# A change to a kernel

A Trainium2 kernel in raw Bass. Each change is traced through the code before it is run; then its result is given, and at the end why.

## The inputs

From the reference program:

~~~python
D_MODEL = 1024
BATCH = 1
SEQ = 256
DEPTH = 2
GRID_W = 64
D_GROUP = 256
N_GROUPS = 4
D_MIX = N_GROUPS * D_GROUP
HEAD_DIM = 64
CONV_A_WIDTH = 31
CONV_B_WIDTH = 3
SWA_Q_HEADS = D_GROUP // HEAD_DIM
SWA_KV_HEADS = 2
SWA_WINDOW = 128
SWA_BLOCK = 128
NA_HEADS = D_GROUP // HEAD_DIM
NA_KH_MAX = 8
NA_KW = 16
ROPE_THETA = 10000.0
EPS = 1e-6
NEG_INF = -1e30
SPLIT_SIZES = (
    D_GROUP, D_GROUP, D_GROUP,
    D_GROUP, D_GROUP, D_GROUP, D_GROUP,
    SWA_Q_HEADS * HEAD_DIM, SWA_KV_HEADS * HEAD_DIM,
    SWA_KV_HEADS * HEAD_DIM, D_GROUP,
    NA_HEADS * HEAD_DIM, NA_HEADS * HEAD_DIM,
    NA_HEADS * HEAD_DIM, D_GROUP,
)
D_IN = sum(SPLIT_SIZES)
D_MIX_2 = D_MODEL
FOX_WIDTH = D_MIX_2 // 4
DIL_WIDTH = D_MIX_2 // 4
HGRN_WIDTH = D_MIX_2 // 2
FOX_HEADS = FOX_WIDTH // HEAD_DIM
DIL_HEADS = DIL_WIDTH // HEAD_DIM
HGRN_EXPAND = 128
HGRN_HEADS = HGRN_WIDTH // HGRN_EXPAND
HGRN_VDIM = HGRN_WIDTH // HGRN_HEADS
HGRN_FDIM = HGRN_HEADS * HGRN_EXPAND
def setup_inputs(seed=0):
    out = dict(first_inputs(seed))
    for name, value in second_inputs(seed + 1).items():
        if name != "x":
            out[name + "_2"] = value
    return out
def setup_inputs(seed=0):
    import zlib
    import numpy as np
    out = dict(_drawn_inputs(seed))
    spreads = {}
    factors = {'conv_a_b': 4.641,
     'ln_a_g': 3.039,
     'ln_a_b': 8.0,
     'swa_sink': 8.0,
     'na_rpb': 5.955,
     'ffn1_norm_2': 4.644,
     'mix_norm_2': 4.104,
     'hgrn_lower_bounds_2': 31.968,
     'hgrn_out_norm_2': 22.678,
     'ffn2_norm_2': 5.581,
     'final_norm_2': 8.283}
    for name, (base, spread) in spreads.items():
        noise = np.random.default_rng([zlib.crc32(name.encode()), seed]).standard_normal(out[name].shape)
        drawn = base * np.exp(spread * noise) if base else spread * noise
        out[name] = jnp.asarray(drawn.astype(out[name].dtype))
    for name, factor in factors.items():
        out[name] = (out[name] * factor).astype(out[name].dtype)
    return out
~~~

## The kernel

This version passes the check below. Parts that the changes do not touch are left out, as marked.

~~~python
from contextlib import ExitStack
import numpy as np
import concourse.bass as bass
from concourse import mybir
F32 = mybir.dt.float32
F32R = mybir.dt.float32r
I32 = mybir.dt.int32
U8 = mybir.dt.uint8
ACT = mybir.ActivationFunctionType
ALU = mybir.AluOpType
X = mybir.AxisListType.X
P = 128
D = 1024
S = 256
KT = D // P
NT = S // P
DEPTH = 2
G = 256
HD = 64
NH = 4
# ... lines 21 to 23 left out
GRID_W = 64
# ... lines 25 to 30 left out
RING = 3
EPS = 1e-6
# ... lines 33 to 35 left out
LN_SPLIT = 2.0 ** -60
# ... lines 37 to 47 left out
NPROJ = 14
# ... lines 49 to 58 left out
CHUNKS = [4, 4, 4, 5, 5, 5, 5, 5, 4]
# ... lines 60 to 75 left out
NORMS = DEPTH + 3 * DEPTH
GAINS = NORMS + 2
# ... lines 78 to 81 left out
LAST_ORDER = [0, 2, 1, 3]
A_CW, A_CB, A_LG, A_LB, A_BW, A_ROWS = 0, 62, 64, 66, 68, 74
B_HN, B_LB, B_ROWS = 0, 4, 8
B_A, B_L1M, B_C1, B_KS, B_ALL = 8, 12, 16, 20, 24
C_ID, C_ROT1, C_SWAP, C_ROT2, C_COS, C_SIN, C_SWA, C_FOX, C_DIL, C_FREQ, C_FXB, NCONST = (
    0, 128, 256, 384, 512, 768, 1024, 1536, 2048, 2560, 2562, 2574)
FXR = 16
FX_TMP, FX_HI, FX_SIGN, FX_ONE, FX_SCALE, FX_BIAS = 0, 1, 2, 3, 4, 8
# ... lines 90 to 96 stand in the diff
    c[:, C_ID:C_ID + P] = np.eye(P)
    for i in range(P):
        d = i % HD
        if d < HD // 2:
            c[i + HD // 2, C_ROT1 + i] = -1.0
        else:
            c[i - HD // 2, C_ROT1 + i] = 1.0
# ... lines 104 to 142 left out
def stacks_kernel(nc, a, out):
    with ExitStack() as ctx:
# ... lines 145 to 148 left out
        def sem(name):
            return ctx.enter_context(nc.semaphore(name))
# ... lines 151 to 160 left out
        xn = probs[:].rearrange("p t d -> p (t d)").rearrange("p (t d) -> p t d", t=NT)
# ... lines 162 to 170 left out
        cst = sb("cst", [P, NCONST])
        masks = sb("masks", [P, MASKS, P], U8)
        cos2 = sb("cos2", [P, S])
        sin2 = sb("sin2", [P, S])
        gain = pT
        rows = sb("rows", [P, 4, P])
# ... lines 177 to 180 left out
        sink_all = sb("sink_all", [P, DEPTH * NH])
# ... lines 182 to 186 left out
        ss, ms, rstd, rstd_2 = small[:, 0:2], small[:, 2:4], small[:, 4:6], small[:, 6:8]
        neg_max, row_sum, row_inv = small[:, 8:16], small[:, 16:24], small[:, 24:32]
        sink_e = small[:, 32:36]
        ss_2, ms_2 = small[:, 60:62], small[:, 62:64]
        hss, hms, hrs = small[:, 36:44], small[:, 44:52], small[:, 52:60]
        minus_half = sb("minus_half", [P, 8])
# ... lines 193 to 210 left out
        x_gain = wk[:, 2048:4096].rearrange("p (t d) -> p t d", t=NT)
# ... lines 212 to 214 left out
        ident = cst[:, C_ID:C_ID + P]
        rot1 = cst[:, C_ROT1:C_ROT1 + P]
        swap = cst[:, C_SWAP:C_SWAP + P]
        rot2 = cst[:, C_ROT2:C_ROT2 + P]
        padded = y_f[0:DEPTH * NH * RPB_ROWS, 0:2 * P].rearrange("n (a c) -> n a c", a=2)
        flip = rows[:, 3, :]
        pos_i = rows[:, 0:2, :].rearrange("p a b -> p (a b)").bitcast(I32)
# ... lines 222 to 226 left out
        shifted = nc.dram_tensor("rpb_shifted", (DEPTH * NH * RPB_ROWS, GRID_W, GRID_W), F32).ap()
        raw_in = [sem(f"raw_in{r}") for r in range(RING)]
        hi_ready = sem("hi_ready")
        lo_ready = sem("lo_ready")
        slot_done = sem("slot_done")
# ... lines 232 to 238 stand in the diff
        rpb_a, rpb_b, rpb_s = sem("rpb_a"), sem("rpb_b"), sem("rpb_s")
        gain_in = sem("gain_in")
        bias_in = sem("bias_in")
# ... lines 242 to 248 left out
        x_block = sem("x_block")
        x_gained = sem("x_gained")
# ... lines 251 to 254 left out
        ss_ready = sem("ss_ready")
        rstd_ready = sem("rstd_ready")
# ... lines 257 to 288 left out
        exp_ready = sem("exp_ready")
        xq_ready = sem("xq_ready")
# ... lines 291 to 297 stand in the diff
            return n if n < DEPTH else n + 1
        def rms_count(n):
# ... lines 300 to 311 left out
        def _(sp):
            def load(base, i, first, second):
                r = i % RING
                sp.wait_ge(lo_ready, base + i + 1)
                sp.sem_inc(sp_step, 1)
# ... lines 317 to 324 stand in the diff
                        dst = w_raw[:, i, :].rearrange("p (k c) -> p k c", k=KT)[:, k]
# ... lines 326 to 331 stand in the diff
                        :, bass.ds(l * (NH * RPB_ROWS) + (HORDER[s_] * RPB_ROWS + 7 - r), GRID_ROWS), :]
                    dst = na_bias[(r % 2) * GRID_W:(r % 2 + 1) * GRID_W, r // 2, s_, :]
                    sp.dma_start(dst.rearrange("p (a b) -> p a b", b=GRID_W), src).then_inc(bias_in, 16)
            def mixer(base, l, w_in, w_out, order, cols, wout):
                bias_at = 7 if l else 9
                for i, name in enumerate(order):
                    if base == 0 and i < 2:
                        continue
# ... lines 340 to 345 stand in the diff
                for j, g in enumerate(wout):
                    src = rows_of(w_out, l)
                    dst = w_raw[:, (NPROJ + j) % RING, :].rearrange("p (k c) -> p k c", k=2)
                    load(base, NPROJ + j, (dst[:, 0], src[:, 2 * g]), (dst[:, 1], src[:, 2 * g + 1]))
            def ffn(base, l, wg, wu, wd):
                def gate_up(b, i, col):
                    dst = w_raw[:, i % RING, :].rearrange("p (k c) -> p k c", k=KT)
                    load(b, i, (dst[:, :, 0:P], rows_of(wg, l)[:, :, bass.ds(col, P)]),
                         (dst[:, :, P:G], rows_of(wu, l)[:, :, bass.ds(col, P)]))
                def down(b, i, tile):
                    dst = w_raw[:, i % RING, :].rearrange("p (k c) -> p k c", k=2)
                    src = wd.rearrange("l (k p) c -> p l k c", p=P)[:, l]
                    load(b, i, (dst[:, 0:1], src[:, bass.ds(tile, 1)]), (dst[:, 1:2], src[:, bass.ds(tile + 1, 1)]))
                gate_up(base, 0, 0)
                gate_up(base, 1, P)
                with sp.Fori(0, FFN_TURNS) as j:
# ... lines 362 to 374 left out
                mixer(base + FFN, l, a["w_in_2"], a["w_out_2"], ORDER_2, COLS_2, WOUT_2)
                ffn(base + FFN + LAYER_1, l, a["ffn2_w_gate_2"], a["ffn2_w_up_2"], a["ffn2_w_down_2"])
# ... lines 377 to 386 stand in the diff
            def link(ins):
                links[0] += 1
                ins.then_inc(act_chain, 1)
                act.wait_ge(act_chain, links[0])
# ... lines 391 to 393 left out
            def round_hi(base, base3, i):
# ... lines 395 to 397 left out
                nc.scalar.activation(w_hi[:, r, :], w_raw[:, r, :], ACT.Copy).then_inc(hi_ready, 1)
            def square(t):
                nc.scalar.activation(xn[:, t, :], x[:, t, :], ACT.Square,
                                     accum_out=ss[:, t:t + 1]).then_inc(ss_ready, 1)
            def square_gained(t):
                act.wait_ge(ss_ready, (DEPTH + 1) * 2)
                act.wait_ge(x_gained, t + 1)
                nc.scalar.activation(xn[:, t, :], x_gain[:, t, :], ACT.Square,
                                     accum_out=ss_2[:, t:t + 1]).then_inc(ss_ready, 1)
            def normed_x(t):
                act.wait_ge(rstd_ready, DEPTH * 2 + t + 1)
                nc.scalar.activation(x[:, t, :], x_gain[:, t, :], ACT.Copy, scale=rstd[:, t:t + 1])
# ... lines 410 to 415 left out
            def norm(n, base, base3):
                round_h(n, (0, 1))
                for t in range(NT):
                    act.wait_ge(x_block, n * 4 + 3 + t)
                    square(t)
                round_hi(base, base3, RING - 1)
                round_h(n, (2, 3))
            def spread_rows(n):
                act.wait_ge(rb_written, n + 1)
                nc.scalar.activation(row_scale[:], big[:, 0, 0:S], ACT.Copy).then_inc(rb_ready, 1)
            def copy_out(base, i, p, q):
                act.wait_ge(slot_done, base + i + 4)
                for t in range(NT):
                    ins = nc.scalar.activation(proj[:, p, t * S:(t + 1) * S], pj[:, p % 2, t * S:(t + 1) * S], ACT.Copy,
                                               scale=rstd[:, t:t + 1])
                ins.then_inc(evacuated(q)[0], 1)
            def gate_tanh(p, g):
                act.wait_ge(gate_done, g + 1)
                nc.scalar.activation(tanh[:], proj[:, p, :], ACT.Tanh, scale=0.5).then_inc(tanh_ready, 1)
            def softmax_exp(un, u, has_sink, keys=S):
                act.wait_ge(probs_max, un + u + 1)
                c = 4 * (u % 2)
                for h in range(NH):
                    pr = probs[:, u % 2, h * S:h * S + keys]
                    ins = nc.scalar.activation(pr, pr, ACT.Exp, bias=neg_max[:, c + h:c + h + 1],
                                               accum_out=row_sum[:, c + h:c + h + 1])
# ... lines 442 to 444 left out
            def tap_products(l, k0, k1):
                act.wait_ge(conv_src, l + 1)
                for k in range(k0, k1):
                    c, j = POOL_TAPS[k + 1]
                    into_ring(l * PRODS + k, conv_in[:, c, j:j + S], parA_all[:, l, A_CW + 2 * j + c:A_CW + 2 * j + c + 1])
            def into_ring(n, src, w):
                if n >= PROD_RING:
                    act.wait_ge(prod_used, n - PROD_RING + 1)
                nc.scalar.activation(fz[:, n % PROD_RING, :], src, ACT.Copy, scale=w).then_inc(prod_full, 1)
            def inverse_copy(u, written):
                act.wait_ge(aux_written, written)
                nc.scalar.activation(inv_rows[:, u % 2, :], aux[:, 0:2 * P], ACT.Copy).then_inc(aux_read, 1)
            def second_key(l):
                act.wait_ge(aux_written, l * AUX_1 + 3)
                nc.scalar.activation(kc[:, 1, :], aux[:, 0:S], ACT.Copy).then_inc(aux_read, 1)
            def short_products(l):
                act.wait_ge(short_in, l + 1)
                for c in range(2):
                    w = [parA_all[:, l, A_BW + 2 * j + c:A_BW + 2 * j + c + 1] for j in range(TAPS_B)]
                    nc.scalar.activation(proj[:, ORDER_1.index("b_c"), c * S:(c + 1) * S], cb_in[:, c, 0:S], ACT.Copy,
                                         scale=w[0]).then_inc(short_first, 1)
                    for j in range(1, TAPS_B):
                        into_ring(l * PRODS + TAP_PRODS + 2 * c + j - 1, cb_in[:, c, j:j + S], w[j])
            def pt_copy(un, u, mx, keys=S):
                act.wait_ge(pt_written, un + u + 3)
                act.wait_ge(mix_written, mx + 1)
                dst, src = pT[:], big[:, 2:4, :].rearrange("p a b -> p (a b)")
                nc.scalar.activation(dst.rearrange("p (h k) -> p h k", k=S)[:, :, 0:keys],
                                     src.rearrange("p (h k) -> p h k", k=S)[:, :, 0:keys], ACT.Copy).then_inc(pt_read, 1)
# ... lines 474 to 483 stand in the diff
            def half_hi(i, half):
                c = slice(half * 1024, (half + 1) * 1024)
                act.wait_ge(w_half[2 * i + half], 16)
# ... lines 487 to 498 stand in the diff
            half_hi(0, 0)
            act.wait_ge(gT_ready, 1)
# ... lines 501 to 505 left out
            for t in range(NT):
                act.wait_ge(x_block, 3 + t)
                square(t)
# ... lines 509 to 514 left out
            def bounds_log():
                act.wait_ge(setup_dve, 2)
                nc.scalar.activation(parB_all[:, :, B_A:B_A + 4], parB_all[:, :, B_A:B_A + 4], ACT.Ln)
                nc.scalar.activation(parB_all[:, :, B_C1:B_C1 + 4], parB_all[:, :, B_C1:B_C1 + 4], ACT.Ln,
                                     scale=1.0 / LN_SPLIT)
                nc.scalar.activation(parB_all[:, :, B_L1M:B_L1M + 4], parB_all[:, :, B_L1M:B_L1M + 4],
                                     ACT.Ln).then_inc(setup_act, 1)
            for l in range(DEPTH):
                base, base3, un = l * LAYER_1, l * (LAYER_1 // RING), l * 4
                gates = 0
                for i, name in enumerate(ORDER_1):
                    if i == 7:
# ... lines 527 to 532 stand in the diff
                        gate_tanh(i, l * GATES_1 + gates)
                        gates += 1
                    if SC_1 + 1 <= i < SC_1 + 5:
# ... lines 536 to 546 stand in the diff
                    if i == 12:
                        short_products(l)
                round_hi(base, base3, NPROJ + RING)
# ... lines 550 to 554 left out
                nc.scalar.activation(tanh[:], conv_acc.rearrange("p c w -> p (c w)"), ACT.Tanh,
                                     scale=0.5).then_inc(ln_tanh, 1)
                for j in range(1, NWOUT - 1):
                    round_hi(base, base3, NPROJ + j + RING)
                norm(l + 1, base + LAYER_1, base3 + LAYER_1 // RING)
# ... lines 560 to 565 left out
            def ffn(n, base, base3, fb):
                def cross_copy(b, i, parity):
                    act.wait_ge(slot_done, b + i + 4)
                    nc.scalar.activation(tmp_cross[parity].rearrange("p (c s) -> p c s", s=S),
                                         wide[:, 2 * parity:2 * parity + 2, S:2 * S], ACT.Copy).then_inc(cross_ready, 1)
# ... lines 571 to 592 left out
            for l in range(DEPTH):
# ... lines 594 to 634 left out
                def query_tanh():
                    act.wait_ge(gate_done, l * GATES_2 + DEPTH * GATES_1 + 1)
                    for q, buf in ((2, tanh), (3, y_f)):
                        act.wait_ge(*evacuated(mq + q))
                        nc.scalar.activation(buf[:], proj[:, q, :], ACT.Tanh, scale=0.5).then_inc(tanh_ready, 1)
                def bound_log():
                    nc.scalar.activation(bound, bound, ACT.Ln, bias=1.0).then_inc(soft_ready, 1)
                def fox_hi():
                    act.wait_ge(ffc_ready, l + 1)
                    nc.scalar.activation(fox_r, ffz, ACT.Copy, scale=1.0 / SCALE).then_inc(fxhi_ready, 1)
                def fox_factors():
                    act.wait_ge(fxv_ready, l + 1)
                    for h in range(NH):
                        nc.scalar.activation(fox_l[:, h, :], fox_r.bitcast(F32), ACT.Identity,
                                             scale=fxb[:, FX_SCALE + h:FX_SCALE + h + 1],
# ... lines 650 to 662 left out
                def head_copy(t):
# ... lines 664 to 666 left out
                    nc.scalar.activation(rev[:, c], aux, ACT.Square).then_inc(ho_copied, 1)
                    act.wait_ge(ho_copied, l * NT + t + 1)
                    act.sem_inc(aux_read, 1)
                for i, name in enumerate(ORDER_2):
# ... lines 671 to 702 left out
                    if LV_2 <= i <= LV_2 - 1 + LEVELS:
# ... lines 704 to 707 left out
                for jj in range(NWOUT - 1):
                    round_hi(mb, mb3, NPROJ + jj + RING)
                    if jj == 0 and l == DEPTH - 1:
                        act.wait_ge(mix_written, l * 4 + 8 + 5)
                        load_gain(GAINS - 1)
                norm(l * 3 + 4, mb + LAYER_1, mb3 + LAYER_1 // RING)
                spread_rows(l * 3 + 4)
                ffn(l * 3 + DEPTH + 2, mb + LAYER_1, mb3 + LAYER_1 // RING, l * (2 * FT) + FT)
# ... lines 716 to 724 stand in the diff
            def link(ins):
                links[0] += 1
                ins.then_inc(dve_chain, 1)
                dve.wait_ge(dve_chain, links[0])
# ... lines 729 to 737 left out
            def split_y(src, kt, cols, ready, count):
                hi = y_hi[:, kt:kt + 2, cols] if src.shape[1] == 2 else y_hi[:, kt, cols]
                lo = y_lo[:, kt:kt + 2, cols] if src.shape[1] == 2 else y_lo[:, kt, cols]
# ... lines 741 to 752 stand in the diff
                    for kt in (2 * pair, 2 * pair + 1):
                        v.scalar_tensor_tensor(out=h_lo[:, kt, :], in0=x_turned(kt), scalar=gain_of(n, kt),
                                               in1=h_hi[:, kt, :].bitcast(F32), op0=ALU.mult,
                                               op1=ALU.subtract).then_inc(h_ready, 1)
            def add_to_x(section, b, sem_, count, factor):
                dve.wait_ge(sem_, count)
                xs = x[:, b % 2, (b // 2) * 512:(b // 2 + 1) * 512]
                v.scalar_tensor_tensor(out=xs, in0=big[:, b, :], scalar=factor, in1=xs,
                                       op0=ALU.mult, op1=ALU.add).then_inc(x_block, 1)
            def gained(t):
                v.tensor_tensor(x_gain[:, t, :], x[:, t, :], gain[:], ALU.mult).then_inc(x_gained, 1)
            def section_end(section, base, slots, factor, split):
# ... lines 765 to 771 left out
                if n == DEPTH:
                    dve.wait_ge(gain_in, 16)
                    dve.wait_ge(x_block, n * 4 + 4)
# ... lines 775 to 777 left out
                if n == DEPTH:
                    dve.wait_ge(rstd_ready, rms_count(n) * 2 + 2)
# ... lines 780 to 808 left out
            def finish(un, u, has_sink):
# ... lines 810 to 814 left out
                dve.sem_inc(inv_ready, 1)
            def rotate(n, q, cos, sin, width, out):
# ... lines 817 to 825 left out
                v.tensor_tensor(out, out, tmp[:, 0:w], ALU.add).then_inc(qk_ready, 1)
            dve.sem_inc(lo_ready, 3)
            dve.sem_inc(sc_read, 1)
            dve.sem_inc(mix_read, 1)
            dve.sem_inc(gate_done, 1)
            dve.sem_inc(prod_ready, 2)
            dve.sem_inc(xq_ready, 1)
# ... lines 833 to 837 left out
            for half in range(2):
                dve.wait_ge(x_in[half], 16)
                dve.sem_inc(x_block, 2)
# ... lines 841 to 844 left out
            dve.sem_inc(aux_read, 1)
# ... lines 846 to 885 left out
            def bounds_logs():
# ... lines 887 to 892 left out
                v.tensor_scalar(parB_all[:, :, B_KS:B_KS + 4], l1m, LN_HALF, None, ALU.add).then_inc(setup_dve, 1)
# ... lines 894 to 898 left out
            for l in range(DEPTH):
# ... lines 900 to 906 left out
                def taps(j0, j1):
                    for j in range(j0, j1):
                        w = parA_all[:, l, A_CW + 2 * j:A_CW + 2 * j + 1]
                        src = conv_in[:, 0, j:j + S]
# ... lines 911 to 934 left out
                for i, name in enumerate(ORDER_1):
# ... lines 936 to 967 left out
                    if i in DVE_TAPS_AT:
                        done = sum(n for at, n in DVE_TAPS_AT.items() if at < i)
                        taps(done, done + DVE_TAPS_AT[i])
                        if done + DVE_TAPS_AT[i] == DVE_TAPS:
                            dve.sem_inc(conv_part, 1)
# ... lines 973 to 980 left out
                    if name in ("a_v", "c_z", "d_z", "b_z", "a_z"):
                        dve.wait_ge(tanh_ready, l * GATES_1 + gates + 1)
                        gates += 1
                        if name == "a_v":
                            v.scalar_tensor_tensor(out=conv_in[:, :, PAD_A:PAD_A + S], in0=tanh[:].rearrange(two, s=S),
                                                   scalar=1.0, in1=proj[:, ix["a_u"], :].rearrange(two, s=S),
                                                   op0=ALU.add, op1=ALU.mult).then_inc(gate_done, 1)
                            dve.wait_ge(gate_done, l * GATES_1 + gates + 1)
                            dve.sem_inc(conv_src, 1)
                        else:
                            v.scalar_tensor_tensor(out=proj[:, i, :], in0=tanh[:], scalar=1.0, in1=proj[:, i, :],
                                                   op0=ALU.add, op1=ALU.mult).then_inc(gate_done, 1)
# ... lines 993 to 995 left out
                    if l == 0 and i == 2:
                        dve.wait_ge(table_in, TABLES)
                        for k in range(DEPTH):
                            for s_, h in enumerate(HORDER):
# ... lines 1000 to 1007 stand in the diff
                split_y(y_f[:].rearrange(two, s=S), 2, slice(0, S), yb_ready, l + 1)
                n = step_aux()
                dve.wait_ge(aux_written, n + 1)
                for c in range(2):
                    ins = v.tensor_scalar(conv_acc[:, c], aux[:, c * S:(c + 1) * S], parA_all[:, l, A_LG + c:A_LG + c + 1],
                                          parA_all[:, l, A_LB + c:A_LB + c + 1], ALU.mult, ALU.add)
# ... lines 1014 to 1016 left out
                dve.sem_inc(ln_ready, 1)
# ... lines 1018 to 1020 left out
                link(v.scalar_tensor_tensor(out=ca, in0=tanh[:], scalar=1.0, in1=ca, op0=ALU.add, op1=ALU.mult))
                link(v.scalar_tensor_tensor(out=y_f[:], in0=ca, scalar=0.25, in1=proj[:, ix["a_z"], :],
                                            op0=ALU.mult, op1=ALU.mult))
                split_y(y_f[:].rearrange(two, s=S), 0, slice(0, S), ya_ready, l + 1)
# ... lines 1025 to 1027 left out
            def ffn(n, base, pb, last, between=None):
                def evacuate(pb_, g, turn, parity):
# ... lines 1030 to 1032 left out
                    v.tensor_tensor(both, wide[:, 2 * parity:2 * parity + 2, 0:S],
                                    tmp_cross[parity].rearrange(view, s=S), ALU.add).then_inc(pj_read[parity], 1)
# ... lines 1035 to 1037 left out
                def activation(pb_, g, parity):
                    dve.wait_ge(silu_ready, pb_ + g + 1)
                    yv = y_f[:, parity * S:(parity + 1) * S]
                    link(v.tensor_tensor(yv, tmp_act[parity][:, 0:S], tmp_act[parity][:, S:2 * S], ALU.mult))
                    hi, lo = y_hi[:, g % 4, :], y_lo[:, g % 4, :]
                    link(v.tensor_copy(hi, yv))
                    v.tensor_tensor(lo, yv, hi.bitcast(F32), ALU.subtract).then_inc(prod_ready, 1)
# ... lines 1045 to 1071 left out
            for l in range(DEPTH):
# ... lines 1073 to 1083 left out
                def aux_in(what):
                    dve.wait_ge(aux_written, ax2 + AUX_IX_2[what] + 1)
                    dve.sem_inc(dve_step, 1)
# ... lines 1087 to 1126 left out
                def take_sums():
                    v.copy_predicated(at_in[:, 0], spread_mask(UPPER), at_x[:])
                    aux_in("flip")
                    v.copy_predicated(at_in[:, 1], spread_mask(UPPER), by_head[:, :, ::-1]).then_inc(aux_read, 1)
                    aux_in("cross")
                    v.tensor_copy(at_x[:].rearrange("p h t -> p (h t)"), aux).then_inc(aux_read, 1)
# ... lines 1133 to 1144 left out
                def first_four():
# ... lines 1146 to 1153 left out
                    dve.sem_inc(ff_ready, 1)
# ... lines 1155 to 1159 left out
                    v.scalar_tensor_tensor(out=ex, in0=kk, scalar=0.0, in1=xq, op0=ALU.max,
                                           op1=ALU.add).then_inc(soft_used, 1)
                    dve.wait_ge(fflog_ready, l + 1)
                    v.tensor_tensor_scan(ffz, ffs, ffm, 0.0, ALU.mult, ALU.add).then_inc(ffc_ready, 1)
# ... lines 1164 to 1170 left out
                    for g, (q, buf) in enumerate(((2, tanh), (3, y_f))):
                        dve.wait_ge(tanh_ready, g0 + g + 1)
                        v.scalar_tensor_tensor(out=proj[:, q, :], in0=buf[:], scalar=1.0, in1=proj[:, q, :],
                                               op0=ALU.add, op1=ALU.mult).then_inc(gate_done, 1)
                    copy_out(mb, 4, "fq", mq + 4)
                    dve.wait_ge(soft_ready, l * 2 + 2)
                    link(v.tensor_tensor(fwd, fwd, bound, ALU.add))
                    dve.wait_ge(rev_ready, l + 1)
                    dve.sem_inc(fr_ready, 1)
                def first_level():
# ... lines 1181 to 1184 left out
                    v.scalar_tensor_tensor(out=fox_r, in0=fox_r.bitcast(F32), scalar=fxb[:, FX_HI:FX_HI + 1], in1=ffm,
                                           op0=ALU.mult, op1=ALU.add).then_inc(fxv_ready, 1)
# ... lines 1187 to 1190 left out
                    split_lo(mb, 4 + RING)
                dve.wait_ge(rb_ready, l * 3 + 3 + 1)
                first_four()
                first_level()
                for i, name in list(enumerate(ORDER_2))[LV_2 + 1:]:
                    pl = i - LV_2 - 1
                    split_lo(mb, i - 1 + RING)
# ... lines 1198 to 1205 stand in the diff
                    if 0 <= u - 1 < 4:
                        finish(un, u - 1, False)
                    if 0 <= u < 4:
                        at = (C_FOX if u < 2 else C_DIL) + (u % 2) * S
                        n = causal_keys(u)
                        soft(un, u, cst[:, at:at + n].unsqueeze(1).to_broadcast([P, NH, n]), None, n)
# ... lines 1212 to 1219 left out
                def head_sums(t):
                    dve.wait_ge(ho_copied, l * NT + t + 1)
                    v.tensor_reduce(hss[:, 4 * t:4 * t + 4], rev[:, t * 2 * S:(t + 1) * 2 * S].rearrange("p (h e) -> p h e", h=NH),
                                    X, ALU.add).then_inc(ho_ready, 1)
# ... lines 1224 to 1228 left out
                def head_gate(t):
                    aux_in(f"hn{t}")
                    cols = slice(t * P, (t + 1) * P)
# ... lines 1232 to 1245 left out
                head_gate(0)
                head_gate(1)
                split_lo(mb, NPROJ + RING)
# ... lines 1249 to 1260 stand in the diff
            links = [0]
            def link(ins):
                links[0] += 1
                ins.then_inc(pool_chain, 1)
                pool.wait_ge(pool_chain, links[0])
# ... lines 1266 to 1268 left out
            def inverse_root(out_, sums, scratch_, count, n, ready):
                link(g.tensor_scalar(scratch_, sums, 1.0 / count, EPS, ALU.mult, ALU.add))
                g.tensor_tensor(out_, scratch_, minus_half[:, 0:n], ALU.pow).then_inc(ready, 1)
            def norm(k):
                for t in range(NT):
                    c = slice(t, t + 1)
                    pool.wait_ge(ss_ready, k * 2 + t + 1)
                    pool.sem_inc(pool_step, 1)
                    inverse_root(rstd[:, c], ss[:, c], ms[:, c], D, 1, rstd_ready)
            link(g.memset(minus_half[:], -0.5))
            link(g.tensor_scalar(ms, minus_half[:, 0:NT], -2.0, 0.0, ALU.mult, ALU.add))
            link(g.tensor_tensor(rstd, ms, minus_half[:, 0:NT], ALU.pow))
# ... lines 1281 to 1288 left out
            def spread_table(l):
# ... lines 1290 to 1292 left out
                dst = shifted[l * n:(l + 1) * n]
                for to, src in (
# ... lines 1295 to 1299 left out
                    pool.dma_start(to, src).then_inc(rpb_s, 16)
# ... lines 1301 to 1304 left out
            for l in range(DEPTH):
                def add_product(n, acc):
                    pool.wait_ge(prod_full, n + 1)
                    g.tensor_tensor(acc, acc, fz[:, n % PROD_RING, :], ALU.add).then_inc(prod_used, 1)
# ... lines 1309 to 1312 left out
                pool.sem_inc(pool_step, 1)
# ... lines 1314 to 1320 left out
                pool.sem_inc(pool_step, 1)
                g.tensor_tensor(conv_acc[:, 0], conv_acc[:, 0], part, ALU.add).then_inc(conv_ready, 1)
# ... lines 1323 to 1329 left out
                pool.sem_inc(pool_step, 1)
# ... lines 1331 to 1336 left out
                pool.sem_inc(pool_step, 1)
                g.tensor_tensor(b_c, b_c, b_b, ALU.mult).then_inc(short_conv, 1)
                pool.wait_ge(ho_ready, l + 1)
                pool.sem_inc(pool_step, 1)
# ... lines 1341 to 1343 left out
            for t in range(NT):
                c = slice(t, t + 1)
                pool.wait_ge(ss_ready, (DEPTH + 1) * 2 + t + 1)
                pool.sem_inc(pool_step, 1)
                link(g.tensor_scalar(ms_2[:, c], ss_2[:, c], 1.0 / D, ms_2[:, c], ALU.mult, ALU.add))
                g.tensor_tensor(rstd_2[:, c], ms_2[:, c], minus_half[:, 0:1], ALU.pow).then_inc(rstd_ready, 1)
            for l in range(DEPTH):
# ... lines 1351 to 1356 left out
                for dst, quarter in ((sin2[:], 0.0), (cos2[:], 0.25)):
# ... lines 1358 to 1364 left out
                    link(g.tensor_scalar(dst, dst, 2 * np.pi * quarter, None, ALU.add))
                    link(g.tensor_scalar(dst, dst, 3.1415925, -3.1415925, ALU.min, ALU.max))
                pool.sem_inc(angles_ready, 1)
                norm(l * 3 + 4)
                g.memset(rev, 0.0).then_inc(rev_ready, 1)
                pool.wait_ge(ff_ready, l + 1)
                link(g.tensor_scalar(ffm, ffz, foxb_all[:, l:l + 1], 0.0, ALU.add, ALU.min))
# ... lines 1372 to 1375 left out
                pool.sem_inc(pool_step, 1)
                g.tensor_scalar(ffm, ffz, fxb[:, FX_TMP:FX_TMP + 1], None, ALU.mult).then_inc(ffm_ready, 1)
                for lv in range(LEVELS):
# ... lines 1379 to 1381 left out
                    shape = [P, D // (2 * hn), hn]
                    pool.wait_ge(exp_ready, l * 8 + lv + 1)
                    link(g.tensor_tensor(r[:, :, 0], r[:, :, 0], f[:, :, 1, hn - 1:hn].to_broadcast(shape), ALU.add))
                    g.tensor_tensor(f[:, :, 1], f[:, :, 1], f[:, :, 0, hn - 1:hn].to_broadcast(shape),
                                    ALU.add).then_inc(fr_ready, 1)
                for t in range(NT):
                    c = slice(4 * t, 4 * t + 4)
                    pool.wait_ge(ho_ready, DEPTH + l * NT + t + 1)
# ... lines 1390 to 1396 stand in the diff
            def product(o, a_hi, a_lo, b_hi, b_lo, first, last):
                t_.matmul(o, a_hi, b_hi, start=first, stop=False, skip_group_check=True)
# ... lines 1399 to 1404 left out
            def project(base, i, q_free, bank, kind, between=None):
# ... lines 1406 to 1409 left out
                for half in range(2):
                    fm = kind == "FM" or (kind == "KV" and half == 0)
                    if fm:
                        o = pj[:, bank, half * S:(half + 1) * S]
                        for kt in range(KT):
                            if half * KT + kt in between:
                                between[half * KT + kt]()
                            c = slice(half * P, (half + 1) * P)
# ... lines 1418 to 1449 left out
            def turn_x(n, half):
                pe.wait_ge(x_block, n * 4 + 2 * half + 2)
# ... lines 1452 to 1457 left out
            def spread_rows(n):
                pe.wait_ge(rstd_ready, rms_count(n) * 2 + 2)
# ... lines 1460 to 1464 left out
            def turn_parameters():
                pe.wait_ge(rows_in, ROWS)
# ... lines 1467 to 1550 left out
            pe.sem_inc(slot_done, 3)
            pe.sem_inc(pt_written, 2)
            pe.sem_inc(mix_written, 1)
            pe.wait_ge(ident_in, 16)
            pe.wait_ge(gain_rows_in, 16)
            t_.transpose(aux[:, 3 * P:3 * P + GAINS * KT], rows[0:GAINS * KT, 3, :],
                         ident[0:GAINS * KT, 0:GAINS * KT]).then_inc(gains_T, 1)
            turn_x(0, 0)
            turn_x(0, 1)
            for l in range(DEPTH):
# ... lines 1561 to 1567 left out
                for i, name in enumerate(ORDER_1):
# ... lines 1569 to 1575 left out
                    if i in (4, 5):
                        aux_free()
                        pe.wait_ge(table_in, TABLES)
                        src = "c_q" if i == 4 else "c_kv"
                        pe.wait_ge(*evacuated(l * NPROJ + ix[src]))
# ... lines 1581 to 1660 left out
            for l in range(DEPTH):
# ... lines 1662 to 1684 left out
                for i, name in enumerate(ORDER_2):
                    pl = i - LV_2 - 1
# ... lines 1687 to 1690 left out
                    def level():
                        pe.wait_ge(xq_ready, l * 8 + pl + 2)
                        packed_tile(f"level{i}")
                    def turn_second():
                        aux_free("flip")
                        pe.wait_ge(const_in, CONSTS)
# ... lines 1697 to 1738 left out
                    if i in (7, 8):
                        aux_free(f"turn{i}")
                        src = ix["dq" if i == 7 else "dk"]
# ... lines 1742 to 1784 left out
def kernel(**inputs):
# ... lines 1786 to 1788 left out
    consts, masks = constants()
# ... lines 1790 to 1811 left out
~~~

## The check

Each version is built for the chip and then run in the instruction-level simulator with its race detector on. The run must end, and the outputs must be finite and agree with the reference within bounds. A version can fail by a data race, a semaphore race, a deadlock, NaN or inf, wrong values, a read of memory that it has not written, or a refusal by the build. The simulator fills memory that was never written with NaN and refuses most reads of bytes that still belong to an earlier tile.

## Change 1, to the kernel above

~~~diff
--- before.py
+++ after.py
@@ -90,7 +90,7 @@
 LEVELS = 7
 DIAGONAL, UPPER, MASKS = LEVELS, LEVELS + 1, LEVELS + 2
 LEVEL_AT = [2 * KT, 2 * KT - 1, 2 * KT - 2, 2 * KT - 3, 2 * KT - 4, 2 * KT - 5, 2 * KT - 6]
-FLIP_AT, CROSS_AT = 3, 10
+FLIP_AT, CROSS_AT = 5, 10
 def constants():
     c = np.zeros((P, NCONST + P), np.float32)
     c[np.arange(P), NCONST + P - 1 - np.arange(P)] = 1.0
@@ -232,7 +232,7 @@
         pj_read = [sem("pj_read_even"), sem("pj_read_odd")]
         x_in = [sem("x_in_left"), sem("x_in_right")]
         ident_in, gain_rows_in = sem("ident_in"), sem("gain_rows_in")
-        rows_in, table_in, const_in = sem("rows_in"), sem("table_in"), sem("const_in")
+        rows_in, table_in, swa_in, const_in = sem("rows_in"), sem("table_in"), sem("swa_in"), sem("const_in")
         w_half = [sem(f"w_half_{i}{half}") for i in range(2) for half in "ab"]
         first_hi, first_lo = sem("first_hi"), sem("first_lo")
         gains_T, sink_ready = sem("gains_T"), sem("sink_ready")
@@ -291,7 +291,7 @@
         ho_ready, hms_ready, hon_ready = sem("ho_ready"), sem("hms_ready"), sem("hon_ready")
         yh_ready = sem("yh_ready")
         sp_step, dve_step, pool_step = sem("sp_step"), sem("dve_step"), sem("pool_step")
-        out_ready, stored = sem("out_ready"), sem("stored")
+        out_left, out_right, stored = sem("out_left"), sem("out_right"), sem("stored")
         def causal_keys(u):
             return P if u % 2 == 0 else S
         def gain_row(n):
@@ -317,8 +317,7 @@
                 for dst, src in (first, second):
                     sp.dma_start(dst, src).then_inc(raw_in[r], 16)
             def first_loads():
-                sp.dma_start(x[:, :, 512:1024], a["x"][0].rearrange("(t p) d -> p t d", p=P)[:, :, 512:1024]
-                             ).then_inc(x_in[1], 16)
+                sp.dma_start(x[:, :, 0:512], a["x"][0].rearrange("(t p) d -> p t d", p=P)[:, :, 0:512]).then_inc(x_in[0], 16)
                 for half in range(2):
                     for i in range(2):
                         k, c = slice(half * 4, half * 4 + 4), COLS_1[ORDER_1[i]]
@@ -326,6 +325,11 @@
                         sp.dma_start(dst, rows_of(a["w_in"], 0)[:, k, c:c + G]).then_inc(w_half[2 * i + half], 16)
                 for i in range(2):
                     sp.sem_inc(raw_in[i], 32)
+                sp.dma_start(rows[0:A_ROWS, 0:DEPTH, :], a["rows_1"].rearrange("l r p -> r l p")).then_inc(rows_in, 16)
+                sp.dma_start(rows[0:DEPTH * B_ROWS, DEPTH, :], a["rows_2"]).then_inc(rows_in, 16)
+            def rotations():
+                sp.dma_start(cst[:, C_ROT1:C_SWA], a["consts"][:, C_ROT1:C_SWA]).then_inc(table_in, 16)
+                sp.dma_start(sink_all[:], a["swa_sink"].rearrange("l h -> (l h)").partition_broadcast(P)).then_inc(table_in, 16)
             def relative_bias(l, s_):
                 for r in range(GRID_ROWS):
                     src = shifted.rearrange("n c k -> c n k")[
@@ -340,6 +344,8 @@
                     src = rows_of(w_in, l)[:, :, cols[name]:cols[name] + G]
                     dst = w_raw[:, i % RING, :].rearrange("p (k c) -> p k c", k=KT)
                     load(base, i, (dst[:, 0:4], src[:, 0:4]), (dst[:, 4:8], src[:, 4:8]))
+                    if base == 0 and i == 3:
+                        rotations()
                     if order is ORDER_1 and bias_at <= i < bias_at + NH:
                         sp.wait_ge(rpb_s, (l + 1) * 16 * 5)
                         relative_bias(l, i - bias_at)
@@ -377,10 +383,12 @@
             for r in range(RING - 1):
                 sp.wait_ge(lo_ready, SLOTS + r + 1)
                 sp.sem_inc(raw_in[r], 32)
+            sp.wait_ge(out_left, 1)
+            sp.dma_start(out[0, 0:P, 0:512], x[:, 0, 0:512]).then_inc(stored, 16)
             for t in range(NT):
-                sp.wait_ge(out_ready, t + 1)
-                sp.dma_start(out[0, t * P:(t + 1) * P, :], x[:, t, :]).then_inc(stored, 16)
-            sp.wait_ge(stored, 16 * NT)
+                sp.wait_ge(out_right, t + 1)
+                sp.dma_start(out[0, t * P:(t + 1) * P, 512:D], x[:, t, 512:D]).then_inc(stored, 16)
+            sp.wait_ge(stored, 16 * 2 * NT)
         @block.scalar
         def _(act):
             links = [0]
@@ -474,10 +482,10 @@
             def load_gain(k):
                 act.dma_start(gain[:], a["gains"][k].partition_broadcast(P)).then_inc(gain_in, 16)
             def load_tables():
-                act.dma_start(cst[:, C_SWA:NCONST], a["consts"][:, C_SWA:NCONST]).then_inc(const_in, 16)
+                act.dma_start(cst[:, C_SWA:C_FOX], a["consts"][:, C_SWA:C_FOX]).then_inc(swa_in, 16)
             def load_rest():
                 act.wait_ge(par_T, 1)
-                for dst, src in ((pos_i, a["positions_2"][0].partition_broadcast(P)), (masks[:], a["masks"]),
+                for dst, src in ((cst[:, C_FOX:NCONST], a["consts"][:, C_FOX:NCONST]), (pos_i, a["positions_2"][0].partition_broadcast(P)), (masks[:], a["masks"]),
                                  (flip, a["consts"][:, NCONST:NCONST + P]),
                                  (foxb_all[:], a["fox_forget_bias_2"]), (wff_all[:], a["wff"])):
                     act.dma_start(dst, src, allow_slow_non_contiguous=True).then_inc(const_in, 16)
@@ -487,12 +495,7 @@
                 nc.scalar.activation(w_hi[:, i, c], w_raw[:, i, c], ACT.Copy).then_inc(hi_ready if half else first_hi, 1)
             act.dma_start(cst[:, C_ID:C_ROT1], a["consts"][:, C_ID:C_ROT1]).then_inc(ident_in, 16)
             act.dma_start(rows[0:GAINS * KT, 3, :], a["gains"].rearrange("g (k p) -> (g k) p", p=P)).then_inc(gain_rows_in, 16)
-            act.dma_start(x[:, :, 0:512], a["x"][0].rearrange("(t p) d -> p t d", p=P)[:, :, 0:512]).then_inc(x_in[0], 16)
-            act.dma_start(rows[0:A_ROWS, 0:DEPTH, :], a["rows_1"].rearrange("l r p -> r l p")).then_inc(rows_in, 16)
-            act.dma_start(rows[0:DEPTH * B_ROWS, DEPTH, :], a["rows_2"]).then_inc(rows_in, 16)
-            act.dma_start(cst[:, C_ROT1:C_SWA], a["consts"][:, C_ROT1:C_SWA]).then_inc(table_in, 16)
-            act.dma_start(sink_all[:], a["swa_sink"].rearrange("l h -> (l h)").partition_broadcast(P)
-                          ).then_inc(table_in, 16)
+            act.dma_start(x[:, :, 512:1024], a["x"][0].rearrange("(t p) d -> p t d", p=P)[:, :, 512:1024]).then_inc(x_in[1], 16)
             act.sem_inc(pt_read, 1)
             act.wait_ge(ident_in, 16)
             nc.scalar.activation(tmp[:, 0:1], ident[:, 0:1], ACT.Exp)
@@ -527,6 +530,8 @@
                         second_key(l)
                     if name == "d_v":
                         copy_out(base, i, i, l * NPROJ + i)
+                    if l == 0 and i == 2:
+                        tap_products(l, 0, CHUNKS[0])
                     round_hi(base, base3, i + RING)
                     if name in ("a_v", "c_z", "d_z", "b_z", "a_z"):
                         act.wait_ge(*evacuated(l * NPROJ + i))
@@ -536,11 +541,11 @@
                         pt_copy(un, i - SC_1 - 1, l * 4 + i - SC_1 - 1)
                     if l == 0 and i == 1:
                         load_tables()
-                    if l == 0 and i == 2:
+                    if l == 0 and i == 9:
                         load_rest()
                     if l == 1 and i == 3:
                         bounds_exp()
-                    if 2 <= i < 2 + len(CHUNKS):
+                    if 2 <= i < 2 + len(CHUNKS) and (l or i > 2):
                         tap_products(l, sum(CHUNKS[:i - 2]), sum(CHUNKS[:i - 1]))
                     if SC_1 <= i < SC_1 + 4:
                         softmax_exp(un, i - SC_1, i - SC_1 < 2)
@@ -716,9 +721,22 @@
                 if l < DEPTH - 1:
                     norm(l * 3 + 5, mb + LAYER_1 + FFN, mb3 + (LAYER_1 + FFN) // RING)
                     spread_rows(l * 3 + 5)
-            for t in range(NT):
-                act.wait_ge(x_block, NORMS * 4 + 2 * t + 2)
-                square(t)
+            def last_squares(pos):
+                t, c = LAST_ORDER[pos] % 2, slice(pos % 2 * 512, (pos % 2 + 1) * 512)
+                act.wait_ge(x_block, NORMS * 4 + pos + 1)
+                nc.scalar.activation(xn[:, t, c], x[:, t, c], ACT.Square,
+                                     accum_out=(ss_2 if pos % 2 else ss)[:, t:t + 1]).then_inc(ss_ready, 1)
+            def last_left(t):
+                act.wait_ge(rstd_ready, (GAINS - 1) * 2 + t + 1)
+                act.wait_ge(x_gained, 2 + 2 * t + 1)
+                nc.scalar.activation(x[:, t, 0:512], x_gain[:, t, 0:512], ACT.Copy, scale=rstd[:, t:t + 1]).then_inc(out_left, 1)
+            for pos in range(3):
+                last_squares(pos)
+            last_left(0)
+            last_squares(3)
+            last_left(1)
+            act.wait_ge(out_left, 2)
+            act.dma_start(out[0, P:2 * P, 0:512], x[:, 1, 0:512]).then_inc(stored, 16)
         @block.vector
         def _(dve):
             links = [0]
@@ -741,12 +759,6 @@
                 link(v.tensor_copy(hi, src))
                 v.tensor_tensor(lo, src, hi.bitcast(F32), ALU.subtract).then_inc(ready, 1)
                 dve.wait_ge(ready, count)
-            def scaled(k, t):
-                dve.wait_ge(rstd_ready, k * 2 + t + 1)
-                for c in (slice(0, 512), slice(512, 1024)):
-                    ins = v.scalar_tensor_tensor(out=x[:, t, c], in0=x[:, t, c], scalar=rstd[:, t:t + 1],
-                                                 in1=gain[:, c], op0=ALU.mult, op1=ALU.mult)
-                return ins
             def split_h(n, pairs):
                 for pair in pairs:
                     dve.wait_ge(hhi_ready, n * 4 + pair + 1)
@@ -1000,8 +1012,10 @@
                                 v.tensor_copy(sink_of[:, k, s_:s_ + 1], sink_all[:, k * NH + h:k * NH + h + 1]
                                               ).then_inc(sink_ready, 1)
                     if l == 0 and i == 6:
+                        dve.wait_ge(swa_in, 16)
+                        dve.wait_ge(sink_ready, DEPTH * NH)
+                    if l == 1 and i == 6:
                         dve.wait_ge(const_in, CONSTS)
-                        dve.wait_ge(sink_ready, DEPTH * NH)
                 dve.wait_ge(short_conv, l + 1)
                 link(v.scalar_tensor_tensor(out=y_f[:], in0=proj[:, ix["b_c"], :], scalar=0.5,
                                             in1=proj[:, ix["b_z"], :], op0=ALU.mult, op1=ALU.mult))
@@ -1198,8 +1212,6 @@
                     if pl < LEVELS:
                         take_level(f"level{i}", pl)
                         factors(pl + 1)
-                    else:
-                        take_sums()
                     if name not in ("fv", "dv", "hi0", "hi1"):
                         copy_out(mb, i, name, mq + i)
                     u = i - SC_2
@@ -1249,12 +1261,17 @@
                 split_lo(mb, NPROJ + 1 + RING)
                 section_end(l * 3 + DEPTH + 1, mb, LAYER_1, 1.0, 1)
                 ffn(l * 3 + DEPTH + 2, mb + LAYER_1, fb + FT, l == DEPTH - 1)
+            dve.wait_ge(gain_in, 32)
             for pos, b in enumerate(LAST_ORDER):
                 sem_, count = (acc_done, (NORMS - 1) * 3 + pos + 1) if pos < 3 else (slot_done, SLOTS + 3)
                 add_to_x(NORMS - 1, b, sem_, count, 0.5)
-            dve.wait_ge(gain_in, 32)
+                t, c = b % 2, slice(pos % 2 * 512, (pos % 2 + 1) * 512)
+                dve.wait_ge(x_block, NORMS * 4 + pos + 1)
+                v.tensor_tensor(x_gain[:, t, c], x[:, t, c], gain[:, c], ALU.mult).then_inc(x_gained, 1)
             for t in range(NT):
-                scaled(GAINS - 1, t).then_inc(out_ready, 1)
+                dve.wait_ge(rstd_ready, (GAINS - 1) * 2 + t + 1)
+                dve.wait_ge(x_gained, 2 + 2 * t + 2)
+                v.tensor_scalar(x[:, t, 512:D], x_gain[:, t, 512:D], rstd[:, t:t + 1], None, ALU.mult).then_inc(out_right, 1)
         @block.gpsimd
         def _(pool):
             g = nc.gpsimd
@@ -1390,7 +1407,15 @@
                     pool.sem_inc(pool_step, 1)
                     inverse_root(hrs[:, c], hss[:, c], hms[:, c], P, 4, hms_ready)
                 norm(l * 3 + 5)
-            norm(DEPTH * 3 + 3)
+            for t in range(NT):
+                c, n = slice(t, t + 1), (GAINS - 1) * 2 + 2 * t
+                pool.wait_ge(ss_ready, n + 1)
+                pool.sem_inc(pool_step, 1)
+                link(g.tensor_scalar(ms[:, c], ss[:, c], 1.0 / D, EPS, ALU.mult, ALU.add))
+                pool.wait_ge(ss_ready, n + 2)
+                pool.sem_inc(pool_step, 1)
+                link(g.tensor_scalar(ms[:, c], ss_2[:, c], 1.0 / D, ms[:, c], ALU.mult, ALU.add))
+                g.tensor_tensor(rstd[:, c], ms[:, c], minus_half[:, 0:1], ALU.pow).then_inc(rstd_ready, 1)
         @block.tensor
         def _(pe):
             t_ = nc.tensor
~~~

### Trace

1. Hunks in order.
- FLIP_AT goes 3 to 5, a position inside a projection on the PE.
- New semaphore `swa_in`. `out_ready` becomes `out_left` and `out_right`.
- SP `first_loads`: the left half of x replaces the right half, and the two `rows` loads are appended. New `rotations()` carries the `table_in` loads and runs after slot 3.
- SP tail: one left store and two right stores; the wait is `16 * 2 * NT`.
- ACT `load_tables` is narrowed to C_SWA:C_FOX on `swa_in`. `load_rest` gains C_FOX:NCONST and moves from i=2 to i=9.
- ACT prologue loses the rows, rotation and sink loads and takes x right.
- The first `tap_products` in layer 0 moves ahead of `round_hi`.
- ACT tail: `last_squares` and `last_left`, on ss, ss_2, ss_ready and x_gained.
- DVE: `scaled` is removed; the `const_in` wait becomes `swa_in` at l=0 and `const_in` at l=1.
- DVE second stack: `else: take_sums()` is removed.
- DVE tail: products into x_gain by half, then the right halves of x.
- Pool tail: a two-part mean square.

2. x halves. SP writes `x[:, :, 0:512]` with `x_in[0]`, ACT writes 512:1024 with `x_in[1]`. DVE waits `x_in[half], 16` for each half. Each semaphore still gets one DMA, and the bytes match the names.

3. Do the `rows` loads still come before their readers? Both increment `rows_in` by 16 as before, and the PE waits `rows_in, ROWS`. The later overwrite by pos_i and flip in `load_rest` stays behind `act.wait_ge(par_T, 1)`. This holds.

4. Can `rotations()` close a cycle? It follows the load of slot 3, whose wait is `lo_ready >= 0+3+1 = 4`. DVE gives 3 at the start and the fourth comes with the split of slot 0. DVE waits `table_in, TABLES` only at i=2, and the PE at i=4. The split of slot 0 is needed for projection 0, whose result DVE uses at a_v before it reaches i=2. No cycle appears on the printed lines, and TABLES still counts two DMAs of 16.

5. Constants. Before, `const_in` got one DMA from `load_tables` and five from `load_rest`, so 96. Now `load_rest` has six destinations: the C_FOX part, pos_i, masks, flip, foxb_all, wff_all, again 96. The sliding-window part has its own `swa_in` count of 16, and DVE waits for it at l=0, i=6. DVE waits `const_in` at l=1, i=6, before the second stack reads C_FOX or C_DIL. The printed PE reader, `turn_second`, waits `const_in, CONSTS` itself.

6. `tap_products(l, 0, CHUNKS[0])` before `round_hi` at l=0, i=2. It waits `conv_src >= 1`, which DVE gives after the a_v gate. For a_v, ACT has issued `gate_tanh` in an earlier turn if a_v sits at index 0 or 1; ORDER_1 is left out, but the base code already takes products in the i=2 turn, and the call now sits before i=2's gate. The products for k=0..3 go through `into_ring`. The second condition `(l or i > 2)` prevents a repeat at l=0, i=2, so the chunk is issued once. The value of PROD_RING is left out, and Pool takes products independently of slot 5's rounding on the printed lines.

7. Tail counts. NORMS = 2+6 = 8 and GAINS = 10. The old `norm(9)` waited `ss_ready` 19 and 20. The new Pool loop has n=18 for t=0, waits 19 and 20, then n=20 for t=1, waits 21 and 22. LAST_ORDER [0,2,1,3] gives pos 0: t0 left into ss; pos 1: t0 right into ss_2; pos 2: t1 left into ss; pos 3: t1 right into ss_2. These match. `ms` is formed as ss/D+EPS, then ss_2/D is added, with `link` between. Correct.

8. Tail products. `x_gained` has 2 from the earlier `gained` calls, then reaches 3..6. `last_left(0)` waits 3, `last_left(1)` waits 5; DVE waits 4 and 6. `rstd_ready` waits are 19 and 20, one increment per row tile, as before. The overwrite of x row t follows rstd, which follows both squares of that row, and follows the product. `last_left(0)` precedes `last_squares(3)` on ACT, but needs only the squares at pos 0 and 1, so no cycle. The products go to x_gain, a view of `wk[:, 2048:4096]`, while the last matmuls may still run. What else uses wk there is left out, so this stays open, and it comes at the very end of the run.

9. Stores. Left t=0 on SP after `out_left` 1, left t=1 on ACT after 2, right on SP after `out_right` 1 and 2. Four DMAs give 64 = `16 * 2 * NT`. Both increments of each semaphore come from one engine. The Trainium skill's DMA page says only the full count means all data landed, and the SP wait is for the full count.

10. The removed `take_sums()`. Was that branch ever entered? `first_level` ends with `split_lo(mb, 4 + RING)`, and the loop over `[LV_2 + 1:]` starts with `split_lo(mb, i - 1 + RING)`. Consecutive slots need i-1 = 5, so i = 6 and LV_2 = 5. With NPROJ = 14 names, i runs 6..13 and pl runs 0..7. With LEVELS = 7, pl = 0..6 takes the level branch, and pl = 7 at i = 13 took `take_sums()`, once per layer. The branch was live.

11. Does another call replace it? The diff adds none. `take_sums` stays defined. A call in an untouched omitted line would have run in the base too, doubling its two `aux_read` increments per layer beside the else branch, which fits a passing count poorly. On the printed lines the call is gone.

12. What waited on it? `take_sums` does `aux_in("flip")`, reads `by_head`, `.then_inc(aux_read, 1)`, then `aux_in("cross")`, copies aux to at_x, `.then_inc(aux_read, 1)`. The PE side still has `turn_second` with `aux_free("flip")`, and the cross step at CROSS_AT = 10; FLIP_AT only moved to 5. At i=13 the PE writes the flip into aux, then at position 10 must have aux free for the cross product. That freeing is the `aux_read` increment of the flip read, which no engine issues now. The body of `aux_free` is left out, but the indexed calls and the one-for-one `aux_read` increments show a counted hand-off.

13. Could a later increment fill the gap? Later ones are the head copy, `act.sem_inc(aux_read, 1)` after squaring aux, and DVE's `head_gate` reads, which begin with `aux_in(f"hn{t}")`. All wait for later PE writes to aux, which sit behind the blocked cross step in PE order. DVE and ACT run on to waits on later `aux_written` or PE results, SP to slot waits. No one can supply the missing count. The block is certain in layer 0 of the second stack.

14. Weighing. The first stack's moved loads and waits close by steps 3 to 6. The hand-off missing at i=13 of the second stack comes long before the tail, where the open x_gain question of step 8 lies. If the PE somehow passed, at_in and at_x would be stale and the attention sums wrong, but the counted wait is met first. The forecast is a hang: the PE waits for `aux_read` that DVE no longer gives.

Verdict before the run: it deadlocks (chance of passing: 5 in 100).

### Result

The version deadlocked.

~~~text
DeadlockException: Deadlock detected!
simulate(): machine quiescent with 50 timeline(s) still parked — deadlock:
  core 0 I-1654: parked on SemWait { wait: SyncWait { sync_type: semaphore, id: 160, ant_name: Some("aux_written"), wait_mode: sem_ge_imm, wait_value: Some(37), wait_reg: None }, receive_overhead_ns: 8 }
  core 0 I-3457: parked on SemWait { wait: SyncWait { sync_type: semaphore, id: 105, ant_name: Some("slot_done"), wait_mode: sem_ge_imm, wait_value: Some(86), wait_reg: None }, receive_overhead_ns: 7 }
  core 0 I-415: parked on SemWait { wait: SyncWait { sync_type: semaphore, id: 104, ant_name: Some("lo_ready"), wait_mode: sem_ge_imm, wait_value: Some(89), wait_reg: None }, receive_overhead_ns: 0 }
[cut]
~~~

## Trying a fix

Steps 10 to 12 found it: `take_sums()` is gone at `i` = 13. The parked waits `aux_written` 37, `slot_done` 86 and `lo_ready` 89 (list cut, engines unnamed) fit a PE blocked before the cross. Both `aux_read` increments must return, the flip read's before any `copy_out` could wait for that projection.

~~~diff
--- before.py
+++ after.py
@@ -1213,4 +1213,6 @@
                         take_level(f"level{i}", pl)
                         factors(pl + 1)
+                    else:
+                        take_sums()
                     if name not in ("fv", "dv", "hi0", "hi1"):
                         copy_out(mb, i, name, mq + i)
~~~

The flip read frees aux for the cross product, so the PE can finish the projection, and the second read frees it for the next PE write. `FLIP_AT` = 5 still precedes `CROSS_AT` = 10; a left-out PE wait between positions 3 and 5 is a small risk. The rewritten tail has not run yet, and the later use of `x_gain` over `wk` could hide a race. Its printed counts close, so a pass is likely. Chance of passing: 87 in 100.

The patched version passed the check.

The run confirms that the missing reads caused the hang; the patched version was not run on a chip. The patch cures the fault: it restores the deleted `else` branch line for line, so it gives up only that deletion. `FLIP_AT` = 5 and the new tail now pass together, but no run tested either alone. The try guessed at the left-out PE waits between positions 3 and 5.

## Why change 1 failed

A counted buffer needs one release per use, a rule that comes from the code. Before the change the `else` branch released aux after the flip and again after the cross, once per layer. A chip would hang too (not run): the Trainium skill's page on debugging hangs lists an unsatisfiable set of semaphore waits as a cause.

The trace in hindsight. The forecast was right, by the real cause; steps 10 to 13 decided it and hold. Recounted and correct: 96 for `const_in`, 19 to 22 for `ss_ready`, 3 to 6 for `x_gained`, 64 for `stored`.

Steps 12 and 13 rested on left-out lines: the body of `aux_free`, and the place of the flip and cross writes. Step 10 inferred `LV_2 = 5`; step 6 left `ORDER_1` and `PROD_RING` open. The patched version keeps the early `tap_products` and the `x_gain` tail, so the doubts of steps 6 and 8 close in the simulator only.

To carry over. When a change deletes a consumer call from one engine's loop, compute whether its branch is ever taken, then list the release increments inside it and check that the producer engine's counted waits on that buffer still get them.
